# A change to a kernel

A Trainium2 kernel in raw Bass. Each change is traced through the code before it is run; then its result is given, and at the end why.

## The inputs

From the reference program:

~~~python
D_MODEL = 1024
BATCH = 1
SEQ = 2048
DEPTH = 1
MLA_HEADS = 8
MLA_Q_RANK = 256
MLA_KV_RANK = 128
MLA_NOPE_DIM = 64
MLA_ROPE_DIM = 32
MLA_QK_DIM = MLA_NOPE_DIM + MLA_ROPE_DIM
MLA_V_DIM = 64
MLA_WIDTH = MLA_HEADS * MLA_V_DIM
DSA_HEADS = 8
DSA_KV_HEADS = 2
DSA_HEAD_DIM = 64
DSA_WIDTH = DSA_HEADS * DSA_HEAD_DIM
DSA_ROT_DIM = DSA_HEAD_DIM // 4
IDX_HEADS = 8
IDX_DIM = 32
IDX_ROT_DIM = IDX_DIM // 4
INDEX_TOPK_MAX = 256
ROPE_THETA = 500000.0
Q_BLOCK = 128
NORM_EPS = 1e-6
IN_SPLITS = (
    MLA_Q_RANK, MLA_KV_RANK, MLA_ROPE_DIM, MLA_WIDTH,
    DSA_HEADS * DSA_HEAD_DIM, DSA_KV_HEADS * DSA_HEAD_DIM,
    DSA_KV_HEADS * DSA_HEAD_DIM, DSA_WIDTH,
    IDX_HEADS * IDX_DIM, IDX_DIM, IDX_HEADS,
    D_MODEL, D_MODEL,
)
D_IN = sum(IN_SPLITS)
N_MIXERS = 4
EPS = 1e-6
NEG = -1e30
BIG = 1e30
T5_BUCKETS = 32
T5_MAX_DIST = 128
ATTN_HEADS = 16
HEAD_DIM = D_MODEL // ATTN_HEADS
KV_HEADS = 4
GQA = ATTN_HEADS // KV_HEADS
SWA_WINDOW = 128
RWKV_HEAD = 64
def setup_inputs(seed=0):
    out = dict(first_inputs(seed))
    for name, value in second_inputs(seed + 1).items():
        if name != "x":
            out[name + "_2"] = value
    return out
def setup_inputs(seed=0):
    import zlib
    import numpy as np
    out = dict(_drawn_inputs(seed))
    spreads = {}
    factors = {'norm_gain': 8.0,
     'b_merge': 8.0,
     'mla_q_norm': 8.0,
     'mla_kv_norm': 8.0,
     'mla_q_gain': 8.0,
     'mla_k_gain': 8.0,
     'dsa_q_gain': 8.0,
     'dsa_k_gain': 8.0,
     'norm_g_2': 5.798,
     'a_sinks_2': 64.0}
    for name, (base, spread) in spreads.items():
        noise = np.random.default_rng([zlib.crc32(name.encode()), seed]).standard_normal(out[name].shape)
        drawn = base * np.exp(spread * noise) if base else spread * noise
        out[name] = __import__('jax').numpy.asarray(drawn.astype(out[name].dtype))
    for name, factor in factors.items():
        out[name] = (out[name] * factor).astype(out[name].dtype)
    return out
~~~

## The kernel

This version passes the check below. Parts that the changes do not touch are left out, as marked.

~~~python
import math
from contextlib import ExitStack
import numpy as np
import concourse.bass as bass
from concourse import mybir
from concourse.alu_op_type import AluOpType as ALU
F32 = mybir.dt.float32
F32R = mybir.dt.float32r
BF16 = mybir.dt.bfloat16
I32 = mybir.dt.int32
ACT = mybir.ActivationFunctionType
AX = mybir.AxisListType
P = 128
T = 2048
NT = T // P
D = 1024
KD = D // P
GT = 512
NG = T // GT
EPS = 1e-6
H = 8
QK, NOPE, ROPE_M = 96, 64, 32
HD = 64
KV = 2
IDX = 32
# ... lines 26 to 39 left out
    def __call__(self, name, count=None):
# ... lines 41 to 48 left out
class Space:
    def __init__(self, nc, *ranges):
        self.nc, self.ranges = nc, [list(r) for r in ranges]
    def __call__(self, name, shape, dtype=F32):
        size = -(-math.prod(shape[1:]) * (2 if dtype == BF16 else 4) // 32) * 32
        for r in self.ranges:
            if r[1] - r[0] >= size:
                r[0] += size
                return self.nc.alloc_sbuf_tensor_at(name, shape, dtype, offset=r[0] - size)
        raise ValueError(f"no room for {name}")
# ... lines 59 to 72 left out
PARTS = [(A_COLS, 416 + IDX + H), (C_COLS, GT), (B_COLS, GT)]
M_KB, M_QI, M_KI, M_W = GT, GT + P, GT + 3 * P, GT + 3 * P + IDX
BLOCKS = [4, 5, 0, 1, 2, 3]
def front_turn(n):
    i, s = divmod(n, 12)
    if s in (0, 1, 2, 3, 7, 9) and 0 <= i - 2 < NT:
        return "B", i - 2, BLOCKS[(0, 1, 2, 3, 7, 9).index(s)]
    if s in (4, 5) and i + 1 < NT:
        return "X", i + 1, s - 4
    if s == 6 and i < NT:
        return "C", i, 0
    return None
# ... lines 85 to 91 left out
def stage_front(nc, sem, ident, a, h_dram, qkT, qbT, kbT, qiT, kiT, va, vb, wi, bias, mla):
    n_slots = 12 * (NT + 2)
    uses = [("X", 0, 0), ("X", 0, 1)] + [front_turn(n) for n in range(n_slots) if front_turn(n) is not None]
    ring = {use: r for r, use in enumerate(uses)}
    place = lambda t, b: 6 * t + BLOCKS.index(b)
    S = 4
    stores_of = lambda z: 96 if BLOCKS[z % 6] == 5 else 32
    stored_until = lambda z: sum(stores_of(y) for y in range(z % S, z, S))
    with ExitStack() as c:
        sb = lambda n, s, d=F32: c.enter_context(nc.sbuf_tensor(f"b_{n}", s, d))
        wh = [sb(f"wh{x}", [P, KD, w], F32R) for x, (_, w) in enumerate(PARTS)]
        wl = [sb(f"wl{x}", [P, KD, w], F32R) for x, (_, w) in enumerate(PARTS)]
# ... lines 104 to 117 left out
        th = sb("th", [P, S, GT], F32R)
        tl = sb("tl", [P, S, GT], F32R)
        junk = sb("junk", [P, D], BF16)
        rot_p = sb("rot_p", [P, 2, H + KV, ROT_D])
        wi_all = sb("wi_all", [P, NT, H])
# ... lines 123 to 134 left out
        p_t = c.enter_context(nc.psum_tensor("b_p_t", [P, 3, GT], F32))
# ... lines 136 to 144 left out
        const_in, gain_in, pos_in, freq_made, w_hi, w_lo, trig_r, trig, ident_made = (
# ... lines 146 to 151 left out
        (squared, meaned, rooted, x_normed, x_hi, projected, c_kept, c_squared, p_kept, vb_hi, evacuated, c_hi,
         meaned1, rooted1, scaled1, up, q_up, v_hi, up_read, v_lo, spread_done, squared2, meaned2, rooted2, normed,
         gained, roped, roped_p, roped_i, turned, t_hi, wi_made) = (
            sem(f"b_{n}") for n in
            ("squared", "meaned", "rooted", "x_normed", "x_hi", "projected", "c_kept", "c_squared", "p_kept", "vb_hi",
# ... lines 157 to 164 stand in the diff
                                  [(P, 0, 3 * P), (IDX, 3 * P, GT)])
        heads = lambda t: qk[:, t % 2, 0:2 * H * QK].rearrange("p (h d) -> p h d", d=QK)
        head_b = lambda t: pm[:, t % 2, 0:M_QI].rearrange("p (h d) -> p h d", d=HD)
        def free(eng, use):
            eng.wait_ge(released[ring[use] % 3], ring[use] // 3 + 1)
        def is_turned(eng, use):
            eng.wait_ge(turned, ring[use] + 1)
        def raw_of(x, k):
            return raw[(x * KD + k) // 2 % slots][:, k % 2 * GT:k % 2 * GT + PARTS[x][1]]
        def rotate(ops, eng, x, table, t, tmp, done):
# ... lines 175 to 179 left out
            ops.tensor_tensor(tmp[:, 1, 0:n, h:rd], x[:, :, 0:h], spread(sin2, h, rd), ALU.mult)
# ... lines 181 to 186 stand in the diff
                if t >= 2:
                    is_turned(sp, ("X", t - 2, 1))
                sp.dma_start(xt[:, t % 2], a["x"][0][rows(t), :]).then_inc(x_in[t % 2], 16)
            def store_values(t):
                sp.wait_ge(v_lo, 3 * t + 3)
                for dst, h0, h1 in ((va, 0, H), (vb, H, H + KV)):
# ... lines 193 to 213 stand in the diff
                if n >= slots:
# ... lines 215 to 230 left out
            for n in range(n_slots + 1):
                i, s = divmod(n, 12)
                if n == 12 * NT + 1:
                    sp.wait_ge(projected, 3 * NT)
                    for z in range(6 * 4 - S, 6 * 4):
                        sp.wait_ge(t_stored[z % S], stored_until(z) + stores_of(z))
                    sp.wait_ge(v_stored, 32 * 4)
                    mla.load_unit(sp, 0)
                if s == 6 and 2 <= i + 2 < NT:
                    load_x(i + 2)
                if n and front_turn(n - 1) is not None and front_turn(n - 1)[0] == "B":
# ... lines 242 to 253 stand in the diff
                act.wait_ge(x_in[t % 2], 16 * (t // 2 + 1))
# ... lines 255 to 540 left out
        def _(pool):
# ... lines 542 to 622 left out
            for n in range(n_slots):
# ... lines 624 to 628 left out
                if s == 11 and i < NT:
# ... lines 630 to 635 stand in the diff
        def _(pe):
# ... lines 637 to 717 left out
class Attention:
# ... lines 719 to 728 left out
    def pe_start(self, pe): ...
    def dve_start(self, dve): ...
    def act_start(self, act): ...
    def pool_start(self, pool): ...
    def wait_bias(self, dve, n, s): ...
    def place_probs(self, space, r):
# ... lines 735 to 740 stand in the diff
    r, c = 0, 0
    for n, u in enumerate(units):
        at.append([])
        covers.append([])
        for s, keys in enumerate(u["keys"]):
# ... lines 746 to 754 left out
    return max(place for place, (j, s0) in enumerate(unit["blocks"]) if s0 <= s)
# ... lines 756 to 759 left out
    half = -(-keys // (2 * P)) * P
# ... lines 761 to 765 left out
        for place, (j, s0) in enumerate(u["blocks"]):
# ... lines 767 to 769 left out
    pieces, at, begin = [], 0, -trail
# ... lines 771 to 773 left out
        end = max(first[n] - trail, begin)
        for x, step in enumerate(mine):
# ... lines 776 to 784 left out
        step = pieces.pop(0)[1]
# ... lines 786 to 807 left out
def stage_attention(nc, sem, tag, ident, layer, space):
    units = layer.units
    R, S = layer.small, layer.split_ring
# ... lines 811 to 817 left out
    n_b = [sum(len(u["blocks"]) for u in units[:n]) for n in range(len(units) + 1)]
    A = layer.score_banks
    B = 6 - A
    ring = lambda n, place: (n_b[n] + n + place) % B
    n_sub = lambda n, s: 4 * n + s
    with ExitStack() as c:
        sb = lambda n, s, d=F32: space(f"{tag}_{n}", s, d)
# ... lines 825 to 827 left out
        th = sb("th", [P, S, GT], F32R)
        tl = sb("tl", [P, S, GT], F32R)
# ... lines 830 to 836 left out
        p_t = c.enter_context(nc.psum_tensor(f"{tag}_p_t", [P, B, GT], F32))
        p_o = c.enter_context(nc.psum_tensor(f"{tag}_p_o", [P, 2, GT], F32))
        scored, moved, shifted, exped, turned, hi_done, lo_done, multiplied, inverted, inv_turned, spread_done, weighed, out_done = (
# ... lines 840 to 850 stand in the diff
            return rooms[r][:, c0 + k0:c0 + k0 + w]
        @block.sync
        def _(sp):
            ahead = layer.ahead
            for n in range(ahead):
                layer.load(sp, n)
            for n in range(len(units)):
                if n + ahead < len(units):
                    layer.load(sp, n + ahead)
                if n >= 1:
                    sp.wait_ge(out_done, n)
# ... lines 862 to 872 stand in the diff
            i = 0
            behind = []
            def multiply():
                n, place, j, s0 = behind.pop(0)
                b = n_b[n] + place
                if place == 0:
                    layer.wait_values(pe, n)
# ... lines 880 to 937 left out
        def _(dve):
            layer.dve_start(dve)
            i = 0
            for step in steps:
# ... lines 942 to 977 left out
                elif step[0] == "O":
# ... lines 979 to 981 left out
                    if not layer.packed:
                        if n >= 2:
                            dve.wait_ge(stored[n % 2], 16 * (n // 2))
                        nc.vector.tensor_tensor(ot[:, n % 2], p_o[0:HD, n % 2], spread[0:HD, n % 2],
                                                ALU.mult).then_inc(out_done, 1)
                        continue
                    if n >= 2:
# ... lines 989 to 994 stand in the diff
            for step in steps:
                if step[0] == "E":
                    _, n, s, e = step
                    k0, w = exp_pieces(units[n], s, layer.exp_width)[e]
# ... lines 999 to 1003 left out
                elif step[0] == "B":
# ... lines 1005 to 1007 left out
                    if b >= S:
                        act.wait_ge(multiplied, b - S + 1)
                    nc.scalar.activation(th[:, b % S, s0 * P:GT], p_t[:, ring(n, place), s0 * P:GT],
                                         ACT.Copy).then_inc(hi_done, 1)
                elif step[0] == "V":
                    n = step[1]
                    act.wait_ge(inv_turned, n + 1)
                    if n >= 2:
# ... lines 1016 to 1021 stand in the diff
            n_shifted = n_totaled = 0
            for step in steps:
                if step[0] == "S" and step[6]:
# ... lines 1025 to 1030 left out
                    if ch:
                        nc.gpsimd.tensor_scalar(shift[:, n % R, s:s + 1], m, maxes[:, n % R, s, ch - 1:ch],
                                                -layer.scale, ALU.max, ALU.mult).then_inc(shifted, 1)
                    else:
                        nc.gpsimd.tensor_scalar(shift[:, n % R, s:s + 1], m, -layer.scale, None,
                                                ALU.mult).then_inc(shifted, 1)
                elif step[0] == "B" and step[2] == 0 and halved(step[1]):
                    n = step[1]
                    n_totaled += 1
# ... lines 1040 to 1045 stand in the diff
                    if n_totaled:
                        pool.wait_ge(totaled, n_totaled)
                    pool.wait_ge(weighed, n + 1)
                    if n >= 1:
                        pool.wait_ge(out_done, n)
                    nc.gpsimd.tensor_copy(lower[:], halves[HD:P, n % 2]).then_inc(lowered, 1)
                    pool.wait_ge(lowered, n + 1)
                    if n >= 2:
                        pool.wait_ge(stored[n % 2], 16 * (n // 2))
                    nc.gpsimd.tensor_tensor(ot[:, n % 2], halves[0:HD, n % 2], lower[:],
                                            ALU.add).then_inc(out_done, 1)
class Mla(Attention):
    scale = QK ** -0.5
    tag = "mla"
    def __init__(self, nc, qkT, va, oT, bias_job, at, lo_odd):
        self.nc, self.qkT, self.va, self.oT, self.bias_job, self.at = nc, qkT, va, oT, bias_job, at
        self.of = [(h, NG - 1 - g if h % 2 else g) for h in range(H) for g in range(NG)]
        self.units = [dict(keys=[P * (NG * g + s + 1) for s in range(4)],
                           blocks=[(j, max(0, j - 4 * g)) for j in range(4 * g + 4)])
                      for _, g in self.of]
        pairs = {("hi", 0): at, ("hi", 1): at + 7 * H_HALF // 4, ("lo", 0): at + H_HALF, ("lo", 1): lo_odd}
        self.q, self.k = ([[nc.alloc_sbuf_tensor_at(f"mla_{x}_{half}{p}", [QK, T], F32R,
                                                    offset=pairs[half, p] + H_HALF // 8 * z) for p in range(2)]
# ... lines 1069 to 1074 stand in the diff
    def setup(self, nc, sem, space, sems):
        sb = lambda n, s, d=F32: space(f"mla_{n}", s, d)
        self.sems = sems
# ... lines 1078 to 1092 left out
    def sync_unit(self, sp, n):
        if n % NG == 2 and n // NG < self.bias_job.pieces:
            self.bias_job.store(sp, n // NG)
        if n == NG * (H - 3):
            self.index_in.load_first(sp)
        if n == NG * (H - 1):
            sp.wait_ge(self.sems["multiplied"], self.sems["n_b"][n])
# ... lines 1100 to 1105 stand in the diff
    def load_unit(self, sp, n):
        h, g = n // NG, n % NG
        p = h % 2
# ... lines 1109 to 1114 stand in the diff
            return
        if h >= 2 and g == 0:
            sp.wait_ge(self.sems["multiplied"], self.sems["n_b"][NG * (h - 1)])
        for half in range(2):
            sp.dma_start(self.q[half][p][:, at].bitcast(F32), self.qkT[half, h, :, at]).then_inc(done, 16)
            sp.dma_start(self.k[half][p][:, at].bitcast(F32), self.qkT[half, H + h, :, at]).then_inc(done, 16)
# ... lines 1121 to 1128 left out
    def wait_values(self, pe, n): ...
# ... lines 1130 to 1147 left out
def gate_chunks():
    return [(c0 + P * j, row + P * j, func, j if biased else None)
            for c0, row, func, count, biased in ((C_GA, 0, ACT.Silu, 4, False), (C_GB, 512, ACT.Silu, 4, False),
# ... lines 1151 to 1156 stand in the diff
    return first + [(n, g) for n in range(PAIRED, len(gate_chunks())) for g in range(NG)]
def index_steps(tiles, chunks):
    order = gate_order()
    total = len(order) * KD
# ... lines 1161 to 1166 left out
    steps, given = [("W", 0), ("W", 1)], 0
# ... lines 1168 to 1183 left out
        before, after = tiles[n - 1] if n else None, tiles[n - 2] if n >= 2 else None
# ... lines 1185 to 1195 left out
        done = 0
        for place, _, step in sorted(marks):
# ... lines 1198 to 1210 left out
class IndexInputs:
    def __init__(self, nc, space, at, qiT, kiT, wi, h_dram, w_in, b_merge):
        self.nc, self.qiT, self.kiT, self.wi, self.h_dram, self.w_in, self.b_merge = (
            nc, qiT, kiT, wi, h_dram, w_in, b_merge)
        self.hT = [nc.alloc_sbuf_tensor_at(f"i_hT_{n}", [P, NT, KD, P], F32R, offset=at + H_HALF * x)
                   for x, n in enumerate(("hi", "lo"))]
        sb = lambda n, s, d=F32: space(f"i_{n}", s, d)
# ... lines 1218 to 1221 left out
        self.ws = sb("ws", [P, KD, P])
        self.k_in, self.bias_in, self.w_loaded = (nc.alloc_semaphore(name=f"i_{n}")
                                                  for n in ("k_in", "bias_in", "w_loaded"))
        self.q_in, self.h_in = ([nc.alloc_semaphore(name=f"i_{n}{x}") for x in range(count)]
# ... lines 1226 to 1231 stand in the diff
    def wait_mask(self, eng):
        eng.wait_ge(self.m_stored, 16 * NT)
    def load_h(self, sp, g):
        s = slice(4 * g, 4 * g + 4)
        for half in range(2):
            sp.dma_start(self.hT[half][:, s].rearrange("p t k n -> p t (k n)").bitcast(F32), self.h_dram[half, :, s])\
                .then_inc(self.h_in[g], 16)
    def load_w(self, sp, n):
        c0 = gate_chunks()[n][0]
        sp.dma_start(self.ws[:], self.w_in[:, c0:c0 + P].rearrange("(k p) n -> p k n", p=P))\
            .then_inc(self.w_loaded, 16)
# ... lines 1243 to 1248 left out
    def load_first(self, sp):
# ... lines 1250 to 1252 left out
        for r in range(4):
            sp.dma_start(self.k[IDX * r:IDX * (r + 1)].bitcast(F32), self.kiT[r % 2]).then_inc(self.k_in, 16)
# ... lines 1255 to 1257 left out
def stage_index(nc, sem, ident, given, space, mask, gates, after):
    with ExitStack() as c:
# ... lines 1260 to 1267 stand in the diff
        score = sb("score", [P, 2, T + 8])
# ... lines 1269 to 1278 left out
        count = sb("count", [P, 1])
# ... lines 1280 to 1287 left out
        gone = sb("gone", [P, 8])
# ... lines 1289 to 1295 stand in the diff
                                    "stepped", "counted", "turned", "made", "fixed"))
# ... lines 1297 to 1301 left out
        place = {t: x for x, t in enumerate(tiles)}
        steps = index_steps(tiles, chunks)
        wanted, order = gate_chunks(), gate_order()
        ob_of = lambda u: last_ob[:] if u == len(order) - 1 else ob[:, u % 2]
        load_at = {2: 2, order.index((1, NG - 1)): 3, order.index((2, 3)): 4}
        load_at.update({order.index((n - 1, 2)): n + 1 for n in range(4, len(wanted) - 1)})
        n_after, n = {}, 0
# ... lines 1309 to 1321 stand in the diff
                    given.load_w(sp, load_at[u])
                if u == len(order) - 3:
# ... lines 1324 to 1335 stand in the diff
            n = 0
# ... lines 1337 to 1367 left out
        def _(act):
            act.wait_ge(bias_in, 16)
            n = 0
            for step in steps:
# ... lines 1372 to 1379 left out
                elif step[0] == "H":
# ... lines 1381 to 1386 left out
                    nc.scalar.activation(above[:, 0:keys], score[:, x % 2, 0:keys], ACT.Sign,
                                         bias=less[:, x % 2:x % 2 + 1],
# ... lines 1389 to 1398 stand in the diff
                    act.wait_ge(filled, u + 1)
                    if 2 <= u < len(order) - 1:
                        act.wait_ge(g_stored[u % 2], 16 * (u // 2))
                    if bias_col is None:
                        nc.scalar.activation(ob_of(u), p_g[:, u % 3], func).then_inc(evacuated, 1)
# ... lines 1404 to 1409 stand in the diff
                           allow_small_or_imprecise_dtypes=True).then_inc(consts, 1)
# ... lines 1411 to 1456 left out
        def _(dve):
            for i in range(HALVINGS + 1):
                nc.vector.memset(halves[:, i:i + 1], 2.0 ** -(i + 1))
            dve.wait_ge(k_in, 80)
            dve.wait_ge(consts, 1)
# ... lines 1462 to 1471 stand in the diff
                t = step[1]
# ... lines 1473 to 1546 left out
class Dsa(Attention):
# ... lines 1548 to 1550 left out
    def __init__(self, nc, qbT, kbT, vb, mask, oT, early, late):
        self.nc, self.qbT, self.kbT, self.vb, self.mask, self.oT = nc, qbT, kbT, vb, mask, oT
        self.k_hi = early("dsa_k_hi", [P, KV, T], F32R)
        self.q = early("dsa_q", [P, 2, H, P], F32R)
# ... lines 1555 to 1562 stand in the diff
        self.sems = sems
    pieces = (slice(0, GT), slice(GT, T))
# ... lines 1565 to 1569 left out
    def load_late(self, sp):
# ... lines 1571 to 1582 stand in the diff
            return
        if t == 2:
            self.index_in.wait_mask(sp)
        sp.wait_ge(self.sems["moved"], self.sems["n_s"][KV * (t - 1)])
        self.load_queries(sp, t)
    def load_queries(self, sp, t):
        at, keys = slice(t * P, (t + 1) * P), P * (t + 1)
        for half in range(2):
            sp.dma_start(self.q[half * HD:(half + 1) * HD, t % 2].bitcast(F32),
                         self.qbT[half].rearrange("j (r d) t -> d (j r) t", d=HD)[:, :, at])\
                .then_inc(self.q_in[t % 2], 16)
        sp.dma_start(self.m[:, t % 2, 0:keys], self.mask[at, 0:keys]).then_inc(self.m_in[t % 2], 16)
    def wait_scores(self, pe, n):
# ... lines 1596 to 1607 stand in the diff
        dve.wait_ge(self.m_in[n // KV % 2], 16 * (n // KV // 2 + 1))
    def scores(self, out, n, s, k0, w):
        t, g = n // KV, n % KV
# ... lines 1611 to 1617 left out
    def store(self, n):
        t, g = n // KV, n % KV
        rows = self.oT[g * 4 * HD:(g + 1) * 4 * HD, t * P:(t + 1) * P]
# ... lines 1621 to 1635 left out
        self.row = ctx.enter_context(nc.sbuf_tensor("t_row", [WH, 3 * P], F32))
    def start(self, sem, ctx, ps):
        sb = lambda n, s: ctx.enter_context(self.nc.sbuf_tensor(f"t_{n}", s, F32))
        self.hot, self.tab = sb("hot", [32, 3 * P]), sb("tab", [32, WH])
        self.ps = ps
        self.loaded, self.product, self.filled = (sem(f"t_{n}") for n in ("loaded", "product", "filled"))
# ... lines 1642 to 1657 left out
        self.stored = sem("t_stored")
# ... lines 1659 to 1665 left out
UNITS = NT * WKV
CHUNKS = 3
# ... lines 1668 to 1685 left out
class FinalInputs:
    def __init__(self, nc, at, band, w_z, hT, oT):
# ... lines 1688 to 1696 left out
        self.h_in = [nc.alloc_semaphore(name=f"f_h_in{x}") for x in range(2)]
# ... lines 1698 to 1701 left out
        for half in range(2):
# ... lines 1703 to 1708 left out
    n_slots = 3 * (UNITS + 7)
# ... lines 1710 to 1717 left out
        sb = lambda n, s, d=F32: space(f"win_{n}", s, d)
        wh, wl, xt, gain, sink, x_in, const_in = (band.wh, band.wl, band.xt, band.gain, band.sink, band.x_in,
                                                  band.const_in)
# ... lines 1721 to 1730 left out
        th = sb("th", [P, 3, 4, P], F32R)
        tl = sb("tl", [P, 3, 4, P], F32R)
# ... lines 1733 to 1743 left out
        x_stored, stored = (sem(f"win_{n}", 2) for n in ("x_stored", "stored"))
# ... lines 1745 to 1760 left out
        def free(eng, use):
            eng.wait_ge(released[ring[use] % 3], ring[use] // 3 + 1)
# ... lines 1763 to 2133 left out
class BandInputs:
    def __init__(self, nc, ctx, at, x1, gain, sinks, w_qkv):
        self.x1, self.gain_dram, self.sinks, self.w_qkv = x1, gain, sinks, w_qkv
        self.gain = ctx.enter_context(nc.sbuf_tensor("win_gain", [P, KD], F32))
        self.sink = ctx.enter_context(nc.sbuf_tensor("win_sink", [P, WH], F32))
        self.wh, self.wl = ([nc.alloc_sbuf_tensor_at(f"win_w{half}{ch}", [P, KD, GT], F32R,
                                                     offset=at + BAND_W * (2 * ch + x)) for ch in range(CHUNKS)]
                            for x, half in enumerate("hl"))
        self.xt = nc.alloc_sbuf_tensor_at("win_xt", [P, 2, D], F32, offset=at + 2 * CHUNKS * BAND_W)
        self.const_in = nc.alloc_semaphore(name="win_const_in")
        self.x_in = [nc.alloc_semaphore(name=f"win_x_in{x}") for x in range(2)]
# ... lines 2145 to 2149 left out
class MergeInputs:
    def __init__(self, nc, at, oaT, obT, gates, w_branch):
        self.sources, self.gates, self.w_branch = (oaT, obT), gates, w_branch
# ... lines 2153 to 2161 left out
        self.w_in = [nc.alloc_semaphore(name=f"m_w_in{x}") for x in range(2 * KD)]
    def load_o(self, sp, g, y):
        at = slice(g * 2 * P, (g + 1) * 2 * P)
# ... lines 2165 to 2170 left out
    def place(self, n):
        return self.early[n] if n < len(self.early) else self.raw[(n - len(self.early)) % len(self.raw)]
# ... lines 2173 to 2178 left out
def stage_merge(nc, sem, given, gates, w_out, residual, out, rs, at, band):
    GO = 2 * P
    n_groups = T // GO
    KO = 4
    with ExitStack() as c:
# ... lines 2184 to 2187 left out
        sb = lambda n, s, d=F32: space(f"m_{n}", s, d)
# ... lines 2189 to 2193 left out
        wh = sb("wh", [P, KD, D], F32R)
        wl = sb("wl", [P, KD, D], F32R)
# ... lines 2196 to 2203 left out
        m_in, x_in, stored = (sem(f"m_{n}", 2) for n in ("m_in", "x_in", "stored"))
        (w_hi, w_lo, gated, o_hi, o_lo, branched, weighed, summed, a_hi, a_lo, filled, added, squared, meaned,
         rooted) = (
            sem(f"m_{n}") for n in ("w_hi", "w_lo", "gated", "o_hi", "o_lo", "branched", "weighed", "summed", "a_hi",
                                    "a_lo", "filled", "added", "squared", "meaned", "rooted"))
        block = c.enter_context(nc.Block())
        rows = lambda t: slice(t * P, (t + 1) * P)
# ... lines 2211 to 2219 left out
        def _(sp):
            def load_w(n):
                sp.wait_ge(w_lo, n - early + 1 if n < early + len(raw) else n - len(raw) + 1)
                if n < KD:
                    given.load_branch(sp, n)
# ... lines 2225 to 2230 stand in the diff
            def load_m(n):
# ... lines 2232 to 2322 left out
            def round_weights(n):
                act.wait_ge(w_in[n], 16)
                nc.scalar.activation(halves_of(n)[0], given.place(n), ACT.Copy).then_inc(w_hi, 1)
# ... lines 2326 to 2383 left out
            def split_weights(n):
                dve.wait_ge(w_hi, n + 1)
                hi, lo = halves_of(n)
                nc.vector.tensor_tensor(lo, given.place(n), hi.bitcast(F32), ALU.subtract).then_inc(w_lo, 1)
# ... lines 2388 to 2463 left out
    n_groups = T // GO
# ... lines 2465 to 2467 left out
        sb = lambda n, s, d=F32: space(f"f_{n}", s, d)
# ... lines 2469 to 2480 left out
        r_in, stored = (sem(f"f_{n}", 2) for n in ("r_in", "stored"))
# ... lines 2482 to 2486 left out
        rows = lambda t: slice(t * P, (t + 1) * P)
# ... lines 2488 to 2636 left out
def program(nc, a, out):
    with ExitStack() as c:
        sem = Sems(nc)
        dram = lambda n, *s, d=F32: nc.dram_tensor(f"scratch_{n}", s, d).ap()
        gates = dram("gates", 3072, T)
        qkT, va = dram("qkT", 2, 2 * H, QK, T), dram("va", T, 2 * H * HD)
        qbT, kbT, vb = dram("qbT", 2, 4, P, T), dram("kbT", 2, P, T), dram("vb", T, 2 * KV * HD)
        qiT, kiT, wi = dram("qiT", 2, 2, P, T), dram("kiT", 2, IDX, T), dram("wi", T, H)
        h_dram = dram("h", 2, P, NT, D)
        mask = dram("mask", T, T, d=BF16)
# ... lines 2647 to 2650 left out
        ident = c.enter_context(nc.sbuf_tensor("ident", [P, P], F32))
        rs = c.enter_context(nc.sbuf_tensor("rs_2", [P, NT], F32))
        with ExitStack() as c1:
            bias = BiasJob(nc, c1, a["one_hot"], a["t5_table_2"], spread)
            at, end = -(-nc.sbuf_base // 64) * 64, nc.sbuf_usable_end
            rest = Space(nc, (at + 2 * H_HALF, end))
            index_in = IndexInputs(nc, rest, at, qiT, kiT, wi, h_dram, a["w_in"][0],
                                   a["b_merge"][0].rearrange("a n -> (a n)"))
# ... lines 2659 to 2664 stand in the diff
            sem.end_stage()
# ... lines 2666 to 2672 stand in the diff
        band_space = c.enter_context(ExitStack())
        band = BandInputs(nc, band_space, -(-(nc.sbuf_base + 128) // 64) * 64, x1, a["norm_g_2_p"], a["a_sinks_2"][0],
                          a["w_qkv_p"])
# ... lines 2676 to 2682 stand in the diff
        sem.end_stage()
        stage_banded(nc, sem, ident, x1, rs, band, spread, h2T, o2T, at, final)
# ... lines 2685 to 2692 left out
        for c0, n, at in columns:
# ... lines 2694 to 2704 left out
_INS = ["x", "positions", "norm_gain", "w_in", "b_merge", "mla_q_norm", "mla_w_uq", "mla_kv_norm",
# ... lines 2706 to 2712 left out
    given = {name: np.ascontiguousarray(inputs[name]) for name in _INS}
# ... lines 2714 to 2724 left out
~~~

## The check

Each version is built for the chip and then run in the instruction-level simulator with its race detector on. The run must end, and the outputs must be finite and agree with the reference within bounds. A version can fail by a data race, a semaphore race, a deadlock, NaN or inf, wrong values, a read of memory that it has not written, or a refusal by the build. The simulator fills memory that was never written with NaN and refuses most reads of bytes that still belong to an earlier tile. The race detector takes semaphore waits and drains, with what follows from them, as order. Queue order serves between TensorE's matmuls and transposes, except in the row-tile case below; on another engine it does not order a compute instruction's write after an earlier compute instruction's read, whatever the distance. It also counts as data races, when nothing orders them, two engines on one PSUM bank and 32-partition quadrant, reads included; two matmuls from different row tiles of one tiling mode into one bank and quadrant; and two Pool instructions in which different Q7 cores both read or both write the same 16 partitions, the cores being counted from each operand's start partition. A wait on an engine's compute instruction covers its earlier compute instructions. Most reads of SBUF or PSUM bytes last written under another tensor's name are refused, padding included.

## Change 1, to the kernel above

~~~diff
--- before.py
+++ after.py
@@ -157,8 +157,10 @@
              "evacuated", "c_hi", "meaned1", "rooted1", "scaled1", "up", "q_up", "v_hi", "up_read", "v_lo",
              "spread_done", "squared2", "meaned2", "rooted2", "normed", "gained", "roped", "roped_p", "roped_i",
              "turned", "t_hi", "wi_made"))
-        t_stored = sem("b_t_stored", S)
-        v_stored, wi_stored = sem("b_v_stored"), sem("b_wi_stored")
+        t_stored, v_stored, wi_stored = mla.t_stored, mla.v_stored, mla.wi_stored
+        shared = [(NT - 1, b) for b in BLOCKS[2:]]
+        mla.t_all = [(t_stored[z % S], stored_until(z) + stores_of(z) // 2) for z in range(6 * NT - S, 6 * NT)]
+        mla.t_all.append((mla.low_stored, 16 * len(shared)))
         block = c.enter_context(nc.Block())
         rows = lambda t: slice(t * P, (t + 1) * P)
         turned_parts = lambda b: ([(QK, 0, GT)] if b < 4 else [(P, 0, GT)] if b == 4 else
@@ -181,6 +183,18 @@
             ops.tensor_tensor(tmp[:, 0, 0:n, 0:rd], x, spread(cos2, 0, rd), ALU.mult)
             eng.drain()
             ops.tensor_tensor(x, tmp[:, 0, 0:n, 0:rd], tmp[:, 1, 0:n, 0:rd], ALU.add).then_inc(done, 1)
+        def store_half(eng, t, b, half, src, done):
+            x = src[:, place(t, b) % S].bitcast(F32).rearrange("p (j t) -> p j t", t=P)
+            if b < 4:
+                eng.dma_start(qkT[half, 4 * b:4 * b + 4, :, rows(t)].rearrange("h d t -> d h t"),
+                              x[0:QK]).then_inc(done, 16)
+            elif b == 4:
+                eng.dma_start(qbT[half, :, :, rows(t)].rearrange("j p t -> p j t"), x).then_inc(done, 16)
+            else:
+                eng.dma_start(kbT[half, :, rows(t)], x[:, 0]).then_inc(done, 16)
+                eng.dma_start(qiT[half, :, :, rows(t)].rearrange("j p t -> p j t"),
+                              x[:, 1:3]).then_inc(done, 16)
+                eng.dma_start(kiT[half, :, rows(t)], x[0:IDX, 3]).then_inc(done, 16)
         @block.sync
         def _(sp):
             def load_x(t):
@@ -193,21 +207,9 @@
                     sp.dma_start(dst[rows(t), :], vv[:, h0:h1].rearrange("p h x d -> p (h x d)").bitcast(F32))\
                         .then_inc(v_stored, 16)
             def store_turned(t, b):
-                z = place(t, b)
                 free(sp, ("B", t, b))
-                for half, src in ((0, th), (1, tl)):
-                    x = src[:, z % S].bitcast(F32).rearrange("p (j t) -> p j t", t=P)
-                    done = t_stored[z % S]
-                    if b < 4:
-                        sp.dma_start(qkT[half, 4 * b:4 * b + 4, :, rows(t)].rearrange("h d t -> d h t"),
-                                     x[0:QK]).then_inc(done, 16)
-                    elif b == 4:
-                        sp.dma_start(qbT[half, :, :, rows(t)].rearrange("j p t -> p j t"), x).then_inc(done, 16)
-                    else:
-                        sp.dma_start(kbT[half, :, rows(t)], x[:, 0]).then_inc(done, 16)
-                        sp.dma_start(qiT[half, :, :, rows(t)].rearrange("j p t -> p j t"),
-                                     x[:, 1:3]).then_inc(done, 16)
-                        sp.dma_start(kiT[half, :, rows(t)], x[0:IDX, 3]).then_inc(done, 16)
+                for half, src in ((0, th), (1, tl))[0:1 if (t, b) in shared else 2]:
+                    store_half(sp, t, b, half, src, t_stored[place(t, b) % S])
             load_x(0)
             sp.dma_start(gain[:], a["norm_gain_p"]).then_inc(gain_in, 16)
             for n in range(n_w):
@@ -242,12 +244,9 @@
                     store_turned(*front_turn(n - 1)[1:])
                 if s == 3 and 1 <= i <= NT:
                     store_values(i - 1)
-            sp.wait_ge(wi_made, NT)
-            sp.dma_start(wi.rearrange("(t p) h -> p t h", p=P), wi_all[:]).then_inc(wi_stored, 16)
-            sp.wait_ge(wi_stored, 16)
-            for z in range(6 * NT - S, 6 * NT):
-                sp.wait_ge(t_stored[z % S], stored_until(z) + stores_of(z))
-            sp.wait_ge(v_stored, 32 * NT)
+                    if i == NT:
+                        sp.wait_ge(wi_made, NT)
+                        sp.dma_start(wi.rearrange("(t p) h -> p t h", p=P), wi_all[:]).then_inc(wi_stored, 16)
         @block.scalar
         def _(act):
             def square_x(t):
@@ -630,6 +629,10 @@
                     rotate_index(i)
                 if s == 6 and 1 <= i <= NT:
                     gains(i - 1)
+            for n in range(n_slots):
+                if front_turn(n) is not None and front_turn(n)[1:] in shared:
+                    free(pool, front_turn(n))
+                    store_half(pool, *front_turn(n)[1:], 1, tl, mla.low_stored)
             for p in range(2):
                 pool.wait_ge(h_stored[p], 32 * NT // 2)
         @block.tensor
@@ -735,6 +738,9 @@
         return space(f"{self.tag}_probs{r}", [P, self.rooms[r]])
     def sync_unit(self, sp, n): ...
     def sync_end(self, sp): ...
+    def act_end(self, act): ...
+    def dve_end(self, dve): ...
+    def pool_last(self, pool): ...
     rooms = (4 * T, 4 * T)
 def probs_places(units, rooms):
     at, covers, live = [], [], []
@@ -840,11 +846,11 @@
             sem(f"{tag}_{n}") for n in ("scored", "moved", "shifted", "exped", "turned", "hi_done",
                                         "lo_done", "multiplied", "inverted", "inv_turned", "spread_done",
                                         "weighed", "out_done"))
-        stored, lowered, totaled = sem(f"{tag}_stored", 2), sem(f"{tag}_lowered"), sem(f"{tag}_totaled")
+        stored, lowered, totaled = layer.stored, sem(f"{tag}_lowered"), sem(f"{tag}_totaled")
         n_s = [sum(-(-k // GT) for u in units[:n] for k in u["keys"]) for n in range(len(units) + 1)]
         output_read = weighed if layer.packed else out_done
         layer.setup(nc, sem, space, dict(exped=exped, inverted=inverted, multiplied=multiplied, moved=moved,
-                                            lo_done=lo_done, n_b=n_b, n_s=n_s, stored=stored))
+                                            lo_done=lo_done, n_b=n_b, n_s=n_s, scored=scored, turned=turned))
         block = c.enter_context(nc.Block())
         def probs(n, s, k0, w):
             r, c0 = places[n][s]
@@ -862,11 +868,9 @@
                     sp.dma_start(layer.store(n - 1), ot[:, (n - 1) % 2]).then_inc(stored[(n - 1) % 2], 16)
                 layer.sync_unit(sp, n)
             n = len(units) - 1
+            layer.sync_end(sp)
             sp.wait_ge(out_done, n + 1)
             sp.dma_start(layer.store(n), ot[:, n % 2]).then_inc(stored[n % 2], 16)
-            for p in range(2):
-                sp.wait_ge(stored[p], 16 * len(range(p, len(units), 2)))
-            layer.sync_end(sp)
         @block.tensor
         def _(pe):
             layer.pe_start(pe)
@@ -989,6 +993,7 @@
                         dve.wait_ge(out_done, n - 1)
                     nc.vector.tensor_tensor(halves[:, n % 2], p_o[:, n % 2], spread[:, n % 2],
                                             ALU.mult).then_inc(weighed, 1)
+            layer.dve_end(dve)
         @block.scalar
         def _(act):
             layer.act_start(act)
@@ -1016,6 +1021,7 @@
                         act.wait_ge(output_read, n - 1)
                     nc.scalar.activation(spread[:, n % 2], p_t[:, ring(n, len(units[n]["blocks"]))],
                                          ACT.Copy).then_inc(spread_done, 1)
+            layer.act_end(act)
         @block.gpsimd
         def _(pool):
             layer.pool_start(pool)
@@ -1040,6 +1046,8 @@
                     pool.wait_ge(exped, n_exp[n, 3])
                     nc.gpsimd.tensor_tensor(sums[:, n % R, 0], sums[:, n % R, 0], sums[:, n % R, 1],
                                             ALU.add).then_inc(totaled, 1)
+                    if n == len(units) - 1:
+                        layer.pool_last(pool)
                 elif step[0] == "O" and layer.packed:
                     n = step[1]
                     pool.wait_ge(shifted, n_shifted)
@@ -1069,6 +1077,10 @@
                            for half in ("hi", "lo")] for z, x in enumerate("qk"))
         self.v = nc.alloc_sbuf_tensor_at("mla_v", [P, 2, NT, P], F32R, offset=at + H_HALF // 4)
         self.first_in = [nc.alloc_semaphore(name=f"mla_first_in{g}") for g in range(NG)]
+        self.t_stored = [nc.alloc_semaphore(name=f"b_t_stored{x}") for x in range(4)]
+        self.v_stored, self.wi_stored, self.low_stored = (nc.alloc_semaphore(name=f"b_{n}_stored")
+                                                          for n in ("v", "wi", "low"))
+        self.stored = [nc.alloc_semaphore(name=f"mla_stored{p}") for p in range(2)]
     def place_probs(self, space, r):
         return self.nc.alloc_sbuf_tensor_at(f"mla_probs{r}", [P, 4 * T], F32,
                                             offset=self.at + (5 * r + 2) * H_HALF // 4 - r * H_HALF // 2)
@@ -1100,6 +1112,14 @@
             self.index_in.load_h(sp, 0)
     def sync_end(self, sp):
         self.bias_job.finish(sp)
+        sp.wait_ge(self.index_in.w_split, 1)
+        self.index_in.load_w(sp, 1)
+    def act_end(self, act):
+        act.wait_ge(self.sems["scored"], self.sems["n_s"][-1])
+        self.index_in.round_weights(act, 0)
+    def dve_end(self, dve):
+        dve.wait_ge(self.sems["scored"], self.sems["n_s"][-1])
+        self.index_in.split_weights(dve, 0)
     def load(self, sp, n):
         if n:
             self.load_unit(sp, n)
@@ -1109,6 +1129,13 @@
         if h == 0:
             at, blocks = slice(g * GT, (g + 1) * GT), slice(4 * g, 4 * g + 4)
             done = self.first_in[g]
+            if g == 1:
+                sp.wait_ge(self.v_stored, 32 * (NT - 1))
+            if g == NG - 1:
+                for stored, count in self.t_all:
+                    sp.wait_ge(stored, count)
+                sp.wait_ge(self.v_stored, 32 * NT)
+                sp.wait_ge(self.wi_stored, 16)
         elif g == 0:
             at, blocks, done = slice(0, T), slice(0, NT), self.in_[p]
         else:
@@ -1151,6 +1178,7 @@
                                                  (C_MA, 1024, ACT.Sigmoid, 16, True))
             for j in range(count)]
 H_HALF = NT * KD * P * 4
+I_W = 2 * 2 * KD * P * 4
 PAIRED = 2
 def gate_order():
     first = [(n, g) for g in range(NG) for n in range(PAIRED)]
@@ -1226,6 +1254,17 @@
                                 for n, count in (("q_in", 2), ("h_in", NG)))
         self.g_stored = [nc.alloc_semaphore(name=f"i_g_stored{x}") for x in range(2)]
         self.m_stored = nc.alloc_semaphore(name="i_m_stored")
+        self.w_hi, self.w_split = (nc.alloc_semaphore(name=f"i_{n}") for n in ("w_hi", "w_split"))
+    def place_weights(self, at):
+        self.wh, self.wl = (self.nc.alloc_sbuf_tensor_at(f"i_w{half}", [P, 2, KD, P], F32R, offset=at + I_W // 2 * x)
+                            for x, half in enumerate("hl"))
+    def round_weights(self, act, chunk):
+        act.wait_ge(self.w_loaded, 16 * (chunk + 1))
+        self.nc.scalar.activation(self.wh[:, chunk % 2], self.ws[:], ACT.Copy).then_inc(self.w_hi, 1)
+    def split_weights(self, dve, chunk):
+        dve.wait_ge(self.w_hi, chunk + 1)
+        self.nc.vector.tensor_tensor(self.wl[:, (chunk + 1) % 2], self.ws[:], self.wh[:, chunk % 2].bitcast(F32),
+                                     ALU.subtract).then_inc(self.w_split, 1)
     def wait_gates(self, sp):
         for p in range(2):
             sp.wait_ge(self.g_stored[p], 16 * (NG * len(gate_chunks()) // 2))
@@ -1260,8 +1299,7 @@
         sb = lambda n, s, d=F32: space(f"i_{n}", s, d)
         hT, q, k, w, bias_m, ws = given.hT, given.q, given.k, given.w, given.bias_m, given.ws
         k_in, q_in, h_in, bias_in, w_loaded = given.k_in, given.q_in, given.h_in, given.bias_in, given.w_loaded
-        wh = sb("wh", [P, 2, KD, P], F32R)
-        wl = sb("wl", [P, 2, KD, P], F32R)
+        wh, wl, w_split = given.wh, given.wl, given.w_split
         last_ob = nc.alloc_sbuf_tensor_at("i_last_ob", [P, GT], F32, offset=space.ranges[0][0] - 4 * GT)
         ob = sb("ob", [P, 2, GT])
         relu = sb("relu", [P, 3, WIDE])
@@ -1289,7 +1327,7 @@
         p_s = c.enter_context(nc.psum_tensor("i_p_s", [P, 2, WIDE], F32))
         p_l = c.enter_context(nc.psum_tensor("i_p_l", [P, GT], F32))
         p_g = c.enter_context(nc.psum_tensor("i_p_g", [P, 3, GT], F32))
-        w_hi, w_split, filled, evacuated = (sem(f"i_{n}") for n in ("w_hi", "w_split", "filled", "evacuated"))
+        filled, evacuated = (sem(f"i_{n}") for n in ("filled", "evacuated"))
         stored, g_stored, q_later = given.m_stored, given.g_stored, sem("i_q_later", 2)
         consts, scored, relued, summed, masked, started, signed, stepped, counted, turned, made, fixed = (
             sem(f"i_{n}") for n in ("consts", "scored", "relued", "summed", "masked", "started", "signed",
@@ -1309,13 +1347,15 @@
         for t in tiles:
             n += H * len(chunks(t))
             n_after[t] = n
+        def store_gate(eng, u):
+            n, g = order[u]
+            row = wanted[n][1]
+            eng.wait_ge(evacuated, u + 1)
+            eng.dma_start(gates[row:row + P, g * GT:(g + 1) * GT], ob_of(u)).then_inc(g_stored[u % 2], 16)
         @block.sync
         def _(sp):
             for g in range(1, NG):
                 given.load_h(sp, g)
-                if g == 1:
-                    sp.wait_ge(w_split, 1)
-                    given.load_w(sp, 1)
             for u, (n, g) in enumerate(order):
                 if u in load_at:
                     sp.wait_ge(w_split, load_at[u])
@@ -1324,12 +1364,10 @@
                     sp.wait_ge(filled, u)
                     sp.wait_ge(stored, 32)
                     after.load_early(sp)
-                elif u == len(order) - 2:
-                    sp.wait_ge(filled, u)
+                elif u == len(order) - 1:
                     after.load_late(sp)
-                row = wanted[n][1]
-                sp.wait_ge(evacuated, u + 1)
-                sp.dma_start(gates[row:row + P, g * GT:(g + 1) * GT], ob_of(u)).then_inc(g_stored[u % 2], 16)
+                    continue
+                store_gate(sp, u)
         @block.tensor
         def _(pe):
             pe.wait_ge(k_in, 80)
@@ -1389,10 +1427,10 @@
                                          accum_out=signs[:, i % 2:i % 2 + 1]).then_inc(signed, 1)
                 elif step[0] == "W":
                     chunk = step[1]
-                    act.wait_ge(w_loaded, 16 * (chunk + 1))
                     if chunk >= 2:
                         act.wait_ge(filled, order.index((chunk - 2, NG - 1)) + 1)
-                    nc.scalar.activation(wh[:, chunk % 2], ws[:], ACT.Copy).then_inc(w_hi, 1)
+                    if chunk:
+                        given.round_weights(act, chunk)
                 elif step[0] == "G" and step[2] == KD - 1:
                     u = step[1]
                     _, _, func, bias_col = wanted[order[u][0]]
@@ -1404,6 +1442,8 @@
                     else:
                         nc.scalar.activation(ob_of(u), p_g[:, u % 3], func,
                                              bias=bias_m[:, bias_col:bias_col + 1]).then_inc(evacuated, 1)
+                    if u == len(order) - 1:
+                        store_gate(act, u)
         @block.gpsimd
         def _(pool):
             nc.gpsimd.iota(steps8[:], pattern=[[1, 8]], base=0, channel_multiplier=0,
@@ -1462,10 +1502,8 @@
             n = 0
             for step in steps:
                 if step[0] == "W":
-                    chunk = step[1]
-                    dve.wait_ge(w_hi, chunk + 1)
-                    nc.vector.tensor_tensor(wl[:, (chunk + 1) % 2], ws[:], wh[:, chunk % 2].bitcast(F32),
-                                            ALU.subtract).then_inc(w_split, 1)
+                    if step[1]:
+                        given.split_weights(dve, step[1])
                     continue
                 if step[0] in ("G", "H", "R"):
                     continue
@@ -1555,8 +1593,10 @@
         self.m = early("dsa_mask", [P, 2, T], BF16)
         self.k_lo = late("dsa_k_lo", [P, KV, T], F32R)
         self.v = late("dsa_v", [P, NT, KV, P], F32R)
-        self.q_in, self.m_in, self.kv_in = ([nc.alloc_semaphore(name=f"dsa_{n}{x}") for x in range(count)]
-                                            for n, count in (("q_in", 2), ("m_in", 2), ("kv_in", 2)))
+        self.q_in, self.m_in, self.k_in = ([nc.alloc_semaphore(name=f"dsa_{n}{x}") for x in range(count)]
+                                            for n, count in (("q_in", 2), ("m_in", 2), ("k_in", 2)))
+        self.v_in = [nc.alloc_semaphore(name=f"dsa_v_in{x}") for x in range(2)]
+        self.stored = [nc.alloc_semaphore(name=f"dsa_stored{p}") for p in range(2)]
         self.units = [dict(keys=[P * (t + 1)] * 4, blocks=[(j, 0) for j in range(t + 1)])
                       for t in range(NT) for g in range(KV)]
     def setup(self, nc, sem, space, sems):
@@ -1571,12 +1611,12 @@
         for x, at in enumerate(self.pieces):
             self.load_keys(sp, x, self.k_lo, 1)
             sp.dma_start(self.v[:, at.start // P:at.stop // P].bitcast(F32),
-                         self.vb[at].rearrange("(j p) (g e) -> p j g e", p=P, g=KV)).then_inc(self.kv_in[x], 16)
+                         self.vb[at].rearrange("(j p) (g e) -> p j g e", p=P, g=KV)).then_inc(self.v_in[x], 16)
     def load_keys(self, sp, x, dst, half):
         at = self.pieces[x]
         src = self.kbT[half].rearrange("(g d) t -> d g t", d=HD)[:, :, at]
         for rows in (slice(0, HD), slice(HD, P)):
-            sp.dma_start(dst[rows, :, at].bitcast(F32), src).then_inc(self.kv_in[x], 16)
+            sp.dma_start(dst[rows, :, at].bitcast(F32), src).then_inc(self.k_in[x], 16)
     def load(self, sp, n):
         t, g = n // KV, n % KV
         if t < 2 or g:
@@ -1596,12 +1636,15 @@
         t = n // KV
         pe.wait_ge(self.q_in[t % 2], 32 * (t // 2 + 1))
         if n in (0, 4 * KV):
-            pe.wait_ge(self.kv_in[n // (4 * KV)], 16 * 5)
-    def wait_values(self, pe, n): ...
+            pe.wait_ge(self.k_in[n // (4 * KV)], 16 * 4)
+    def wait_values(self, pe, n):
+        if n in (0, 4 * KV):
+            pe.wait_ge(self.v_in[n // (4 * KV)], 16)
     def sync_unit(self, sp, n):
         if n == 4 * KV:
             for p in range(2):
-                sp.wait_ge(self.sems["stored"][p], 16 * KV)
+                sp.wait_ge(self.mla_stored[p], 16 * (NG * H // 2))
+                sp.wait_ge(self.stored[p], 16 * KV)
             self.index_in.wait_gates(sp)
             self.merge_in.load_first(sp)
     def wait_bias(self, dve, n, s):
@@ -2225,6 +2268,8 @@
                 else:
                     sp.dma_start(given.place(n), w_out[rows(n - KD), :]).then_inc(w_in[n], 16)
             def load_o(g):
+                for p in range(2):
+                    sp.wait_ge(given.ob_stored[p], 16 * (NT * KV // 2 - (2 if g < n_groups - 1 else 0)))
                 for y in range(2):
                     sp.wait_ge(o_lo, 2 * g - 1 + y)
                     given.load_o(sp, g, y)
@@ -2659,6 +2704,7 @@
             kept = rest.ranges[0][0]
             mla = Mla(nc, qkT, va, oaT, bias, at, kept)
             mla.index_in = index_in
+            index_in.place_weights(kept)
             stage_front(nc, sem, ident, a, h_dram, qkT, qbT, kbT, qiT, kiT, va, vb, wi, bias, mla)
             sem.end_stage()
             stage_attention(nc, sem, "mla", ident, mla, Space(nc, (kept + H_HALF // 4, end)))
@@ -2666,7 +2712,7 @@
         piece = H_HALF // 4
         dsa = Dsa(nc, qbT, kbT, vb, mask, obT, Space(nc, (at, at + piece), (at + H_HALF, at + H_HALF + piece)),
                   Space(nc, (at + piece, at + 2 * piece), (at + H_HALF + piece, at + H_HALF + 2 * piece)))
-        stage_index(nc, sem, ident, index_in, Space(nc, (kept, end)), mask, gates, dsa)
+        stage_index(nc, sem, ident, index_in, Space(nc, (kept + I_W, end)), mask, gates, dsa)
         sem.end_stage()
         dsa_space = Space(nc, (at + 2 * piece, at + H_HALF), (at + H_HALF + 2 * piece, end))
         w_in, qkv = a["a_w_in_2"][0], (WH + 2 * WKV) * HD
@@ -2676,7 +2722,7 @@
         at = -(-nc.sbuf_base // 64) * 64
         merge_in = MergeInputs(nc, at + 11 * BAND_W, oaT, obT, gates, a["w_branch_p"])
         final = FinalInputs(nc, at, band, w_in[:, qkv:qkv + D], h2T, o2T)
-        dsa.merge_in, dsa.index_in = merge_in, index_in
+        dsa.merge_in, dsa.index_in, dsa.mla_stored, merge_in.ob_stored = merge_in, index_in, mla.stored, dsa.stored
         stage_attention(nc, sem, "dsa", ident, dsa, dsa_space)
         sem.end_stage()
         stage_merge(nc, sem, merge_in, gates, a["w_out"][0], a["x"][0], x1, rs, at, band)
~~~

### Trace

1. Hunks in order:
- front: `t_stored`, `v_stored`, `wi_stored` come from `mla`; `shared` and `mla.t_all` are new.
- `store_half` is factored out. SP skips half 1 of the shared blocks, and Pool issues those on `low_stored`.
- front tail: the final waits are removed and the `wi` store moves to slot s==3, i==NT.
- attention: hooks `act_end`, `dve_end`, `pool_last`; `stored` belongs to the layer; the final `stored` waits are removed and `sync_end` precedes the last store.
- Mla: new semaphores, weight chunk 0 rounded and split in the tail, waits in `load_unit`.
- IndexInputs: `wh`, `wl` placed at `kept`; `w_hi`, `w_split` persist.
- index: `store_gate`, last gate stored from ACT, `load_late` moved to the last u.
- Dsa: `kv_in` split into `k_in` and `v_in`; waits on `mla_stored`.
- merge: waits on `ob_stored`. program: wiring and `Space(kept + I_W, end)`.

2. Front counts. NT=16 and BLOCKS=[4,5,0,1,2,3], so tile 15 has z=90 (b4), 91 (b5), 92..95 (b0..b3). `shared` is exactly z=92..95. Each has `stores_of`=32, and the SP half adds 16, matching `stores_of(z) // 2`. Pool adds 4*16=64 on `low_stored`, matching `16 * len(shared)`. No later block reuses these slots, so the absent 16 starves nobody.

3. Does Pool read `tl` before it is written? `free(pool, ...)` waits on the same `released` value that SP used before storing both halves. It closes the RAW.

4. Could `v_stored >= 32*(NT-1)` = 480 be met by mixed increments of tiles 14 and 15? The source `vv[:, h0:h1]` has no tile index, so it appears to be one buffer, to be refilled only after the previous stores. The wait before that write is left out. The passing use of one semaphore fits it. With that order, tile 15's increments begin after 480 is reached, and the later 512 is the full total.

5. DRAM reads by MLA units. Units 1 and 2 read tiles 4..11, whose turned stores lie behind slot reuse up to z=91. Unit 3 reads tiles 12..15 after `t_all`, `v_stored` 512 and `wi_stored` 16. Later SP loads follow these waits. All store data needed is covered.

6. SBUF sources in flight: front `th`, `vv`, `wi_all` can still be read when MLA begins. The first work of units 0..2 does not wait for `t_all`. MLA writes early at at+0..64K, at+64..80K (low, even), at+80..112K (`probs1`: 7*16K-32K) and from kept+16K upward. Bytes at+112K..128K, the index inputs and kept..kept+16K are loaded for head 1 or later, behind unit 3's wait. Front weights alone take 2*(14592+16384+16384)=94720 bytes, so `th` starts higher. Its exact place depends on left-out allocations. An overlap above kept+16K would race if nothing orders the write after the store; the printed lines do not show one.

7. MLA tail. `sync_end` waits `w_split` 1. DVE gives it after `scored` n_s[-1] and `w_hi` 1; ACT gives `w_hi` after `w_loaded` 16 and the same `scored`. None of these waits for the last SP store, and units up to 30 were stored inside the loop, so no cycle arises.

8. Where do `wh`, `wl` lie? I_W=2*2*8*128*4=16384, so kept..kept+16K: exactly the odd low q and k. Head 7 is their last user, and all scores are counted by `scored`, so the ACT and DVE writes are ordered after PE's reads. `load_w(1)` overwrites `ws` after `w_split` 1, which follows both readers. The index stage then skips chunk 0, and `w_hi` and `w_split` continue from 1. Chunk 1 waits `w_loaded` 32, which is right.

9. `last_ob` uses `space.ranges[0][0] - 4 * GT` = kept+16K-2048. Previously `wh` and `wl` were allocated first, giving the same address. The last chunk 23 uses wl slot 0, so the tail slot is free.

10. Index end. For u=94 SP waits `evacuated` 95, hence `filled` 95. Then `load_late` overwrites tile group 1, last read by u=93. It closes without the removed wait. ACT stores u=95 after `evacuated` 96, and `g_stored` reaches 16*48 on each parity.

11. Last MLA `ot` stores: they are no longer awaited until Dsa unit 8. Index space begins at the same kept+16K as MLA space. MLA `ot` is allocated after `th` and `tl`, probably; the line is left out. An index write over unit 31's source would race unless something orders it after that store's read. The same question arises for the Dsa `ot` against merge buffers. The Trainium skill's DMA page says completion is known only from the full semaphore, so the stage ending alone is no closure. No printed pair of addresses establishes an overlap.

12. Dsa counts. Keys give two high and two low DMAs per piece, 64 = `16 * 4`; values give 16. `wait_values` at n=0 and 8 matches tile 4 = key 512. `mla_stored` 16*16=256 per parity equals 32 units over two. `self.stored` 32 is unchanged.

13. Merge. For g<7 the wait is 16*14=224 per parity, covering tiles 0..13. Unit n=30 was written only after 240 on its parity, so 224 cannot be met by mixed increments. g=7 waits 256. Both are right.

14. Every count, handoff and SP order that is printed closes. The riskiest new accesses are the in-flight SBUF sources at stage borders; for front buffers the line `for stored, count in self.t_all` orders the later loads, while compute writes rest on unseen placement. The forecast leans towards a pass, with a data race there as the main alternative.

Verdict before the run: it passes the check (chance of passing: 57 in 100).

### Result

The version failed with a data race.

~~~text
RaceCondition: Single-core race (core 0)
READ(b_tl) without proper synchronization with prior op WRITE(b_tl) which is DVE instruction #625, but this READ is only synchronized with DVE instructions through #624. The current op is SDMA packets on SWDGE queue 0 (qPoolDynamic) engines 0,1,2,3,4,5,6,7,8,9,10,11,12,13,14,15 (#33 on engine 0).
Prior Instruction I-2936 : DVE TensorTensor wait:S[b_t_hi]>=89 out=[dt.float32r@b_tl_set:[[2048, 96], [1, 512]]] in=[dt.float32@b_p_t_set+512:[[1536, 96], [1, 512]], dt.float32@b_th_set:[[2048, 96], [1, 512]]] op=AluOpType.subtract  update:S[b_released1]++1
Current Instruction I-3471 :  PL DMACopy wait:S[b_released0]>=41 out=[dt.float32@scratch_qkT_set+3147648:[[2048, 96], [196608, 4], [1, 128]]] in=[dt.float32@b_tl_set:[[2048, 96], [128, 4], [1, 128]]] queue=qPoolDynamic mode=Copy oob_is_err=True cce_op=AluOpType.bypass single_packet=False ant_dge_precooked=False  update:S[b_low_stored]+=16
~~~

## Trying a fix

The message has Pool's DMA read `b_tl` while waiting on `b_released0` >= 41, with only DVE #624 covered; #625 is the write pending. Its destination offset is half 1, tile 15, block 0, whose own use has ring index 140: `released[2]` >= 47. The wait printed is that of index 120, which is ("X", 15, 0). The added test `front_turn(n)[1:] in shared` drops the kind, so ("X", 15, 0), ("X", 15, 1) and ("C", 15, 0) match as well as the four "B" turns. Step 3 assumed the "B" wait. The first match reads slot 92 % 4 = 0 while DVE still has block z = 88 to write there. Seven DMAs would also raise `low_stored` to 112, where `t_all` counts 64. The repair must visit each shared block once, under its "B" use. Looping over `shared` itself cures both. SP's call of `store_turned` already stands behind a test for "B".

~~~diff
--- before.py
+++ after.py
@@ -630,8 +630,7 @@
                 if s == 6 and 1 <= i <= NT:
                     gains(i - 1)
-            for n in range(n_slots):
-                if front_turn(n) is not None and front_turn(n)[1:] in shared:
-                    free(pool, front_turn(n))
-                    store_half(pool, *front_turn(n)[1:], 1, tl, mla.low_stored)
+            for t, b in shared:
+                free(pool, ("B", t, b))
+                store_half(pool, t, b, 1, tl, mla.low_stored)
             for p in range(2):
                 pool.wait_ge(h_stored[p], 32 * NT // 2)
~~~

Pool now waits for ring indices 140 to 143, the releases that follow the `tl` writes of z = 92 to 95, and issues four DMAs, so `low_stored` ends at the counted 64. No buffer or semaphore is added, and Pool's earlier loop is complete by then, so a deadlock is unlikely. The remaining risk is a fault hidden behind the first: store sources still in flight at a stage border, whose addresses rest on lines left out. Chance of passing: 82 in 100.

The patched version failed with a data race.

~~~text
RaceCondition: Single-core race (core 0)
WRITE(dsa_ot_21688) without proper synchronization with prior op READ(i_last_ob_14708) that updates i_g_stored1 to 768, but this WRITE only waited on i_g_stored1 >= 752. The prior op is SDMA packets on HWDGE queue of Activation (qActDynamicHW) engines 0,1,2,3,4,5,6,7,8,9,10,11,12,13,14,15 (#0 on engine 0).
Prior Instruction I-19267 : ACT DMACopy wait:S[i_evacuated]>=96 out=[dt.float32@scratch_gates_set+6030848:[[2048, 128], [1, 512]]] in=[dt.float32@i_last_ob_14708_set:[[512, 128], [1, 512]]] queue=qActDynamicHW mode=Copy oob_is_err=True cce_op=AluOpType.bypass single_packet=False ant_dge_precooked=True  update:S[i_g_stored1]+=16
[cut]
~~~

### A second try, on top of the first

The `b_tl` race is gone and a fault it hid shows. `dsa_ot` overlays `i_last_ob`, at `space.ranges[0][0] - 4 * GT`. ACT's store of u = 95 reads that tile and raises `i_g_stored1` to 16 * 48 = 768. The write is ordered only after 752, the 47 odd stores up to u = 93, all of SP. The change moved u = 95 to ACT's queue with `store_gate(act, u)`, so SP's later loads no longer follow its read on a ring, which likely ordered it before. `wait_gates` asks for 768, but in `sync_unit` at n = 8. The message is cut before the writing instruction; `stage_attention` writes `ot` from DVE or Pool, by `packed`. Both follow the value matmuls, so a wait by PE in `wait_values` at n = 0 orders either writer and keeps ACT's store.

~~~diff
--- before.py
+++ after.py
@@ -1640,4 +1640,6 @@
         if n in (0, 4 * KV):
             pe.wait_ge(self.v_in[n // (4 * KV)], 16)
+        if n == 0:
+            self.index_in.wait_gates(pe)
     def sync_unit(self, sp, n):
         if n == 4 * KV:
~~~

PE takes both totals of 768 before the first value product, and `weighed` or `out_done` carries that order to every `ot` write. All 96 gate stores are issued in the index stage and depend on nothing in Dsa, so the wait cannot deadlock, and no count changes. The main risk is the next border: the last Dsa stores may still read `ot` when merge buffers are written over it, which rests on lines left out. Chance of passing: 73 in 100.

The patched version passed the check.

The run confirms that both reported races are closed; the patched version was not run on a chip. Asking PE for both totals gives more order than the `ot` write needs. It holds the first value products, and the PE work behind them, until the gate stores end, so that overlap is given up. ACT's store and Pool's four stores stay. The second try names `out_done` as a carrier of the order, but the `ot` write raises it itself, so it carries nothing to that write. Where `packed` holds, Pool's wait on `weighed` carries the order; the wait by which DVE takes PE's products is in lines left out. That SP's later loads gave the old order rests on left-out lines.

## Why change 1 failed

A use is its whole tuple: `free` looks up `ring[use]`, so a wait for ("X", 15, 0) does not cover the later `tl` write that releases ("B", 15, 0). Before the change `store_turned` took its uses behind the test `front_turn(n - 1)[0] == "B"`. Pool's new loop has no such test.

The second rule: a source tile may be overwritten only after its store has read it. A wait on that store gives this order; so does a wait on a later DMA that runs on every ring the store used, since within a ring a later packet's write comes after an earlier packet's read. The last gate store was SP's before, behind `load_early` and `load_late` but ahead of what SP issues in the Dsa stage. Which later wait then covered the `ot` write rests on left-out lines.

A chip is exposed too. The early Pool read can take stale or half-written `tl`. The harm depends on timing and was not run on a chip.

The trace in hindsight. Step 2 went wrong: "Pool adds 4*16=64 on `low_stored`". It counted the members of `shared`, not the slots that pass the filter. The extra matches are at n = 172, 173 and 186.

Step 3 built on this: "`free(pool, ...)` waits on the same `released` value that SP used" holds only for the four B uses. Step 5's "All store data needed is covered" also took the wait for 64 as its ground, though that wait taken alone can be met in part by the 48 from the three extra stores. Step 14's "Every count, handoff and SP order that is printed closes" is false for the same reason.

Step 13 reached a sound count by the wrong unit. The fifteenth store on parity 0 is unit 28, whose `ot` write waits for 224; unit 30's wait for 240 does not protect that count.

For the second fault, step 9 placed `last_ob` and step 10 counted its store, but neither asked who writes those bytes next. Step 11 looked at `ot` only as the source of late stores. The second run shows it as the target: Dsa's `ot` overlays `last_ob` while ACT's store may still read it. The patched version adds the wait.

To carry over. When a new loop selects tagged uses by part of the tuple, enumerate every kind the generator returns and count the matches. Compare that count with the semaphore total before accepting the wait. When a store moves to another queue, find what next overwrites its source and which wait covers the store there.
